# A change to a kernel

A Trainium2 kernel in raw Bass. Each change is traced through the code before it is run; then its result is given, and at the end why.

## The inputs

From the reference program:

~~~python
D_MODEL = 2048
BATCH = 1
SEQ = 512
DEPTH = 1
DEC_BATCH = 8
DEC_SEQ = 16
PAST_LEN = 128
CHUNK = 64
HEAD_DIM = 64
A_HEADS = 16
A_PREV_CHUNKS = 8
A_REL_CLIP = 128
B_Q_HEADS = 16
B_KV_HEADS = 2
B_WINDOW = 128
B_PREV_CHUNKS = B_WINDOW // CHUNK
A_WIDTH = A_HEADS * HEAD_DIM
B_WIDTH = B_Q_HEADS * HEAD_DIM
B_KV_WIDTH = B_KV_HEADS * HEAD_DIM
IN_SPLITS = (A_WIDTH, A_WIDTH, A_WIDTH, B_WIDTH, B_KV_WIDTH, B_KV_WIDTH, D_MODEL, D_MODEL)
IN_COLS = sum(IN_SPLITS)
PEER_HEADS = 8
PEER_KEYS = 128
PEER_EXPERTS = PEER_KEYS * PEER_KEYS
PEER_QDIM = 256
PEER_TOPK = 16
PEER_BLOCK = 128
LN_EPS = 1e-5
DEEPNORM_ALPHA = (2 * DEPTH) ** 0.25
DEEPNORM_BETA = (8 * DEPTH) ** -0.25
kernel_name = "hybrid_chunk_band_attn_peer_streaming_step"
_drawn_inputs = setup_inputs
def setup_inputs(seed: int = 0) -> dict:
    key = jax.random.key(seed)
    ks = jax.random.split(key, 24)
    f32 = jnp.float32
    nrm = lambda k, shape: jax.random.normal(k, shape, dtype=f32)
    la = min(A_PREV_CHUNKS * CHUNK, PAST_LEN)
    lb = min(B_WINDOW, PAST_LEN)
    col_scale = np.ones((IN_COLS,), dtype=np.float32)
    offs = np.cumsum((0,) + IN_SPLITS)
    col_scale[offs[2]:offs[3]] = DEEPNORM_BETA
    col_scale[offs[5]:offs[6]] = DEEPNORM_BETA
    w_in = nrm(ks[4], (D_MODEL, IN_COLS)) * (D_MODEL ** -0.5) * jnp.asarray(col_scale)
    return {
        "x_prompt": nrm(ks[0], (BATCH, SEQ, D_MODEL)),
        "x_sample": nrm(ks[1], (DEC_BATCH, DEC_SEQ, D_MODEL)),
        "cache_a_k": nrm(ks[2], (DEC_BATCH, la, A_HEADS, HEAD_DIM)),
        "cache_a_v": nrm(ks[3], (DEC_BATCH, la, A_HEADS, HEAD_DIM)) * DEEPNORM_BETA,
        "cache_b_k": nrm(ks[5], (DEC_BATCH, lb, B_KV_HEADS, HEAD_DIM)),
        "cache_b_v": nrm(ks[6], (DEC_BATCH, lb, B_KV_HEADS, HEAD_DIM)) * DEEPNORM_BETA,
        "w_in": w_in,
        "rel_bias_table": 0.5 * nrm(ks[7], (A_HEADS, 2 * A_REL_CLIP + 1)),
        "b_sinks": nrm(ks[8], (B_Q_HEADS,)),
        "w_proj_a": nrm(ks[9], (A_WIDTH, D_MODEL)) * (A_WIDTH ** -0.5) * DEEPNORM_BETA,
        "w_proj_b": nrm(ks[10], (B_WIDTH, D_MODEL)) * (B_WIDTH ** -0.5) * DEEPNORM_BETA,
        "w_out": nrm(ks[11], (D_MODEL, D_MODEL)) * (D_MODEL ** -0.5) * DEEPNORM_BETA,
        "ln1_g": 1.0 + 0.05 * nrm(ks[12], (D_MODEL,)),
        "ln1_b": 0.02 * nrm(ks[13], (D_MODEL,)),
        "peer_w_query": nrm(ks[14], (D_MODEL, PEER_HEADS * PEER_QDIM)) * (D_MODEL ** -0.5),
        "peer_sub_keys_1": nrm(ks[15], (PEER_KEYS, PEER_QDIM // 2)) * ((PEER_QDIM // 2) ** -0.5),
        "peer_sub_keys_2": nrm(ks[16], (PEER_KEYS, PEER_QDIM // 2)) * ((PEER_QDIM // 2) ** -0.5),
        "peer_u": nrm(ks[17], (PEER_EXPERTS, D_MODEL)) * (D_MODEL ** -0.5),
        "peer_v": nrm(ks[18], (PEER_EXPERTS, D_MODEL)) * DEEPNORM_BETA,
        "ln2_g": 1.0 + 0.05 * nrm(ks[19], (D_MODEL,)),
        "ln2_b": 0.02 * nrm(ks[20], (D_MODEL,)),
    }
def setup_inputs(seed=0):
    import zlib
    import numpy as np
    out = dict(_drawn_inputs(seed))
    spreads = {}
    factors = {'rel_bias_table': 2.809, 'b_sinks': 4.613, 'ln2_b': 2.874}
    for name, (base, spread) in spreads.items():
        noise = np.random.default_rng([zlib.crc32(name.encode()), seed]).standard_normal(out[name].shape)
        drawn = base * np.exp(spread * noise) if base else spread * noise
        out[name] = __import__('jax').numpy.asarray(drawn.astype(out[name].dtype))
    for name, factor in factors.items():
        out[name] = (out[name] * factor).astype(out[name].dtype)
    return out
~~~

## The kernel

This version passes the check below. Parts that the changes do not touch are left out, as marked.

~~~python
from contextlib import ExitStack
import numpy as np
import concourse.bass as bass
from concourse import mybir
P = 128
D = 2048
KT_N = D // P
SEQ, DEC_B, DEC_T = 512, 8, 16
T = SEQ + DEC_B * DEC_T
N1 = 2 * P
N2 = T - N1
WAVES = ((0, N1), (N1, N2))
HALF = T // 2
NB = T // P
PAST = 128
HD = 64
PAIRS = 8
PH, TOPK, KEYS = 8, 16, 128
EPS = 1e-5
ALPHA = float(2.0 ** 0.25)
SCALE = HD ** -0.5
NEG = -1e30
EG = 4
GROUPS = KEYS // EG
GT = 32
GBLK = N2 // GT
TAIL = 8
EARLY = 5
HELD = 4
N_EARLY = EG * EARLY
PICKS = PH * TOPK
ROWS = 4
FIRST = 12
GATE_UNITS = 2
GATE_Q = N2 // 4
AHEAD = 8
STEP_A_V, STEP_NORM, STEP_B_U, STEP_B_V, STEP_END = (PICKS, 2 * PICKS, 2 * PICKS + ROWS, 3 * PICKS + ROWS,
                                                     4 * PICKS + ROWS)
ROOM_U, ROOM_V, ROOM_MIXED = 7, 6, (6, 5, 5.5, 4.5)
ROOM = (([ROOM_U] * EG + list(ROOM_MIXED) + [ROOM_V] * EG) * EARLY
        + ([ROOM_U] * EG + [ROOM_V] * EG) * (GROUPS - 2 * EARLY))
ROOM = [r - 2 for r in ROOM[:EG]] + ROOM[EG:-3] + [0] * 3
COST, COST_NORM = 2, 12
def deal():
    steps = [[] for _ in ROOM]
    todo = [(n, COST_NORM if n == STEP_NORM else COST) for n in range(FIRST, STEP_END)
            if not STEP_NORM < n < STEP_B_U]
    scale = sum(ROOM) / sum(c for _, c in todo)
# ... lines 49 to 56 left out
STEPS = deal()
STEPS_LAST = max(k for k, s in enumerate(STEPS) if s)
def place(n):
    return n % (ROWS - 1) if n < FIRST else n % ROWS
def arrivals(n):
    if n < FIRST:
        return n // (ROWS - 1) + 1
    before = FIRST // (ROWS - 1) if place(n) < ROWS - 1 else 0
    return before + (n - FIRST) // ROWS + 1 - (place(n) == ROWS - 1 and n > STEP_NORM)
N_QKV, N_GATE, N_PROJ, N_OUT, N_QUERY = 34, 32, 16, 16, 16
U_QKV = 0
U_GATE = U_QKV + N_QKV
U_PROJ = U_GATE + N_GATE
U_OUT = U_PROJ + N_PROJ
U_QUERY = U_OUT + N_OUT
U_PEER = U_QUERY + N_QUERY
UNITS = U_PEER + 2 * EG * GROUPS
U_LATE = U_PEER + N_EARLY
HALVES = (slice(0, D // 2), slice(D // 2, D))
ROW_KB, ROW_QA, ROW_QB = 16, 18, 26
class Own:
    def __init__(self, eng, sem, apart):
        self.eng, self.sem, self.apart, self.n, self.off = eng, sem, apart, 0, 0
    def done(self, ins):
        ins.then_inc(self.sem, 1)
        self.n += 1
    def wait(self):
        self.eng.wait_ge(self.sem, self.off + self.n)
    def wait_apart(self):
        self.wait()
        self.eng.sem_inc(self.apart, 1)
    def enter(self, i, per):
        self.start, self.per = self.n, per
        self.off = i * per
    def leave(self, trips):
        assert self.n - self.start == self.per, (self.n - self.start, self.per)
        self.n, self.off = self.start + self.per * trips, 0
def build(nc, x_t, wstream, u_rows, v_rows, cka, cva, ckb, cvb, rext, negs, bp_b, bs_b, sinks, lnp, lnrow, subk, consts, pt_out, y_out, n_out):
    f32, f32r, u32 = mybir.dt.float32, mybir.dt.float32r, mybir.dt.uint32
    ALU, ACT = mybir.AluOpType, mybir.ActivationFunctionType
    AX = mybir.AxisListType
    ds = bass.ds
    with ExitStack() as ctx:
        def dram(name, shape):
            return nc.dram_tensor(name, shape, f32).ap()
        def sb(name, shape, dt=f32):
            return ctx.enter_context(nc.sbuf_tensor(name, shape, dt))
        def sem(name):
            return ctx.enter_context(nc.semaphore(name))
# ... lines 106 to 112 left out
        raw = [sb(f"w_raw{s}", [P, D]) for s in range(2)]
# ... lines 114 to 121 left out
        R = sb("work", [P, KT_N * T])
# ... lines 123 to 134 left out
        def area(at, n):
            return R[:, at:at + n]
# ... lines 137 to 172 left out
        bn_s, bn_mv, rstd_n = ln_n[:, 0:24].rearrange("p (c s) -> p c s", c=4), ln_n[:, 24:26], ln_n[:, 26:27]
# ... lines 174 to 190 left out
        banks = ctx.enter_context(nc.psum_tensor("banks", [P, 8, 512], f32))
        def acc(s, h):
            return banks[:, 2 * s + h, 0:WAVES[h][1]]
        def cut(ap, h):
            return ap[:, WAVES[h][0]:WAVES[h][0] + WAVES[h][1]]
        nat = banks[:, 4:8, :].rearrange("p b c -> p (b c)")
        PICK_BANKS = (2, 3, 1)
        s_bank = [banks[:, 4, :], banks[:, 5, :]]
        t_bank, o_bank = banks[:, 6, :], banks[:, 7, :]
        ln_parts = [[(lambda k, h=h: Rt[:, k, HALF * h:HALF * h + HALF], slice(HALF * h, HALF * h + HALF),
                      lambda z, h=h: banks[:, 2 * z + h, 0:HALF]) for h in range(2)],
                    [(lambda k: r_acc[:, k, :], slice(0, N2), lambda z: banks[:, 2 * z, 0:N2])]]
        def sc_parts(s):
            return banks[:, 4 + 2 * s, :], banks[:, 5 + 2 * s, 0:P]
        raw_full = [sem(f"raw_full{s}") for s in range(2)]
        raw_half = [[sem(f"raw_half{s}_{h}") for h in range(2)] for s in range(2)]
        half_read, low_first = sem("half_read"), sem("low_first")
        hi_done, hi_late, split_done, unit_done = sem("hi_done"), sem("hi_late"), sem("split_done"), sem("unit_done")
        mv_in = [sem(f"mv_in{q}") for q in range(KT_N // 2)]
        mvh_done, mv_ready = sem("mvh_done"), sem("mv_ready")
        blank_done = sem("blank_done")
        const_in, tab_done = sem("const_in"), sem("tab_done")
        qkv_evac, gate_evac = sem("qkv_evac"), sem("gate_evac")
        qkv_stored = [sem(f"qkv_stored{s}") for s in range(2)]
        gate_stored = [sem(f"gate_stored{s}") for s in range(2)]
# ... lines 216 to 225 left out
        ln = [{n: sem(f"ln{p}_{n}") for n in ("sum", "centered", "squared", "sq_used", "var", "std", "scaled", "out")}
              for p in range(2)]
        y_out_done = sem("y_out_done")
# ... lines 229 to 239 left out
        hb_taken, hb_stored, n_var, n_std, n_ready, n_stored = (
            sem(n) for n in ("hb_taken", "hb_stored", "n_var", "n_std", "n_ready", "n_stored"))
        g_stored = [sem(f"g_stored{w}") for w in range(2)]
        g4_in, gelu_done, w_prod, wwh_done, w_ready, part_done, out_taken, out_evac = (
            sem(n) for n in ("g4_in", "gelu_done", "w_prod", "wwh_done", "w_ready", "part_done", "out_taken", "out_evac"))
        dve_own = sem("dve_own")
        dve_apart, pool_apart = sem("dve_apart"), sem("pool_apart")
        HEADS = [(hh, i) for hh in range(2) for i in range(4)] + [(0, "sample"), (1, "sample")]
        NS = len(HEADS)
        def width(mix, i):
            if i == "sample":
                return 2 * P
            return P * (i + 1) if mix == "a" else P * min(i + 1, 2)
        T_USES = {m: ([("v", 0), ("v", 1)] if m == "a" else [])
                  + [("t", t) for t in range(6)] + [("c", 0)] + [("t", t) for t in range(6, NS)]
                  for m in "ab"}
        T_BASE = {"a": 2, "b": 2 + len(T_USES["a"]) * PAIRS}
        STEP_BASE = {"a": 0, "b": NS * PAIRS}
        Q_BASE, Q_PER = {"a": 0, "b": 16 * (3 * PAIRS + 1)}, {"a": 16 * 3, "b": 16}
        BIAS_BASE = {"a": 0, "b": 16 * 2 * PAIRS}
        def t_use(mix, j, what, extra=0):
            return T_BASE[mix] + j * len(T_USES[mix]) + T_USES[mix].index(what) + extra
        block = ctx.enter_context(nc.Block())
        @block.sync
        def _(sp):
            for s in range(2):
                if s:
                    sp.wait_ge(mv_in[1], 16)
                sp.dma_start(raw[s][:, :], wstream[s]).then_inc(raw_full[s], 16)
            with sp.Fori(1, U_LATE // 2) as i:
                for s in range(2):
                    sp.wait_ge(split_done, 2 * i + s - 1)
                    sp.dma_start(raw[s][:, :], wstream[ds(2 * i + s, 1)].rearrange("a p c -> p (a c)")) \
                        .then_inc(raw_full[s], 16)
            for s in range(2):
                sp.wait_ge(split_done, U_LATE - 1 + s)
                for h, half in enumerate(HALVES):
                    sp.dma_start(raw[s][:, half], wstream[U_LATE + s][:, half]).then_inc(raw_half[s][h], 16)
            with sp.Fori(1, (UNITS - U_LATE) // 2) as i:
                for s in range(2):
                    for h, half in enumerate(HALVES):
                        if h == 0:
                            sp.wait_ge(low_first, 2 * i + s - 1)
                        else:
                            sp.wait_ge(split_done, U_LATE - 1 + 2 * i + s)
                        sp.dma_start(raw[s][:, half], wstream[ds(U_LATE + 2 * i + s, 1), :, half].rearrange("a p c -> p (a c)")) \
                            .then_inc(raw_half[s][h], 16)
            for k in range(KT_N):
                sp.wait_ge(ln[1]["out"], k + 1)
                for (src, cols, out) in ln_parts[1]:
                    sp.dma_start(y_out[k, :, cols], src(k)).then_inc(y_out_done, 16)
            sp.wait_ge(y_out_done, 16 * KT_N)
        @block.gpsimd
        def _(pool):
            def low(s, pair, h):
                part = HALVES[h]
                pool.wait_ge(hi_late, 4 * pair + 2 * s + h + 1)
                pool.tensor_tensor(w_lo[s][:, part], raw[s][:, part], w_hi[s][:, part].bitcast(f32), ALU.subtract) \
                    .then_inc((low_first, split_done)[h], 1)
            def split(s, pair):
                pool.wait_ge(raw_full[s], 16 * pair + 16)
                pool.sem_inc(pool_apart, 1)
                pool.tensor_scalar(w_hi[s][:, :], raw[s][:, :], 1.0, 0.0, ALU.mult, ALU.add).then_inc(hi_done, 1)
                pool.wait_ge(hi_done, 2 * pair + s + 1)
                for c in range(4):
                    part = slice(D // 4 * c, D // 4 * c + D // 4)
                    last = pool.tensor_tensor(w_lo[s][:, part], raw[s][:, part], w_hi[s][:, part].bitcast(f32), ALU.subtract)
                last.then_inc(split_done, 1)
            def split_next(s, pair):
                pool.wait_ge(unit_done, 2 * pair + s - 1)
                split(s, pair)
            for s in range(2):
# ... lines 312 to 315 left out
            def gather(n):
                pick = n - ROWS if n > STEP_NORM else n
                pool.wait_ge(rows_used, n + 2 if n < FIRST + ROWS - 1 else n + 1)
                pool.sem_inc(pool_apart, 1)
                pool.indirect_dma_start(rows_t[place(n)], None, (u_rows, v_rows)[pick // PICKS % 2],
                                        bass.IndirectOffsetOnAxis(ap=idx_all[:, pick:pick + 1], axis=0)) \
                    .then_inc(rows_in[place(n)], 16)
            def norm_row(z, first):
                pool.wait_ge(rows_used, first + z + 1)
                pool.dma_start(rows_t[z], lnrow[z:z + 1, :].to_broadcast([P, D])).then_inc(rows_in[z], 16)
            def norm_store(blk):
                pool.wait_ge(n_ready, blk + 1)
                pool.dma_start(n_out[blk], rows_t[1]).then_inc(n_stored, 16)
            def block_b():
                pool.wait_ge(rows_used, 2 * PICKS + 3)
                pool.wait_ge(hb_stored, 16)
                pool.dma_start(rows_t[2], hb_s).then_inc(rows_in[2], 16)
            def fetch(n):
                if n in (STEP_NORM, STEP_NORM + 1):
                    norm_row(n - STEP_NORM, STEP_NORM)
                elif n == STEP_NORM + 2:
                    block_b()
                elif n in (STEP_END, STEP_END + 1):
                    norm_row(n - STEP_END, STEP_END)
                elif n < STEP_END and n != STEP_NORM + 3:
                    gather(n)
# ... lines 342 to 381 left out
        def _(pe):
            for first in (s_taken, t_taken, o_taken):
                pe.sem_inc(first, 1)
            def k_step(s, k, dst, k_first, k_last, phase):
                if phase is not None and k % 2 == 0:
                    pe.wait_ge(mv_ready, KT_N * phase + k + 2)
                for n, (a, b) in enumerate(((w_hi, mv_hi), (w_hi, mv_lo), (w_lo, mv_hi))):
                    for h in range(2):
                        last = pe.matmul(acc(dst, h), a[s][:, P * k:P * k + P], b[h][:, k, :],
                                         start=(k == k_first and n == 0), stop=(k == k_last and n == 2))
                return last
            def unit(s, n, free, phase):
                pe.wait_ge(split_done, n + 1)
                pe.wait_ge(*free)
                for k in range(KT_N):
                    last = k_step(s, k, s, 0, KT_N - 1, phase)
                last.then_inc(unit_done, 1)
# ... lines 399 to 416 left out
            def transpose_p(mix, j, t):
                w = width(mix, HEADS[t][1])
                pe.wait_ge(p_ready, STEP_BASE[mix] + NS * j + t + 1)
                pe.wait_ge(t_taken, 1 + t_use(mix, j, ("t", t)))
                for c in range(w // P):
                    last = pe.transpose(t_bank[:, P * c:P * c + P], s_sb[t % 2][:, P * c:P * c + P], ident)
                last.then_inc(t_full, 1)
            def cached_scores(mix, j):
                pe.wait_ge(att_c, 32 * j + 32 if mix == "a" else 32 * PAIRS + 32)
                pe.wait_ge(q_both_ready, (PAIRS if mix == "b" else 0) + j + 1)
                pe.wait_ge(t_taken, 1 + t_use(mix, j, ("c", 0)))
                for b in range(DEC_B):
                    last = pe.matmul(t_bank[:, 32 * b:32 * b + 32], ck_t[:, P * b:P * b + P],
                                     q_both[:, b, :, :], start=True, stop=True)
                last.then_inc(t_full, 1)
# ... lines 432 to 451 left out
            def transpose_v(first, use, src=v_t):
                pe.wait_ge(t_taken, 1 + use)
                for b in (range(4) if first else (4,)):
                    last = pe.transpose(t_bank[:, P * (b % 4):P * (b % 4) + P], src[:, P * b:P * b + P], ident)
                last.then_inc(t_full, 1)
            def attention_pair(mix, j):
                first = U_GATE + 2 * (j + (PAIRS if mix == "b" else 0))
                k_steps = [(s, k) for s in range(2) for k in range(KT_N)]
                def gemm(n):
                    for _ in range(n):
                        s, k = k_steps.pop(0)
                        if k == 0:
                            pe.wait_ge(split_done, first + s + 1)
                            pe.wait_ge(gate_evac, first - U_GATE + s + 1)
                        last = k_step(s, k, s, 0, KT_N - 1, None)
                        if k == KT_N - 1:
                            last.then_inc(unit_done, 1)
# ... lines 469 to 496 left out
            with pe.Fori(0, N_PROJ // 2) as i:
                for s in range(2):
                    m = 2 * i + s
                    pe.wait_ge(split_done, U_PROJ + m + 1)
                    for z in range(2):
                        pe.wait_ge(z_taken, 2 * m + z + 1)
# ... lines 503 to 505 left out
            with pe.Fori(0, N_OUT // 2) as i:
                for s in range(2):
                    unit(s, U_OUT + 2 * i + s, (r_done, 2 * i + s + 1), 2)
            def layer_norm(q):
                for (src, cols, out) in ln_parts[q]:
                    last = pe.matmul(out(0), ones, psum if q else lsum[:, cols], start=True, stop=True)
                last.then_inc(ln[q]["sum"], 1)
                for k in range(KT_N):
                    pe.wait_ge(ln[q]["squared"], k + 1)
                    for (src, cols, out) in ln_parts[q]:
                        last = pe.matmul(out(1), ones, sq_t[k % 2][:, cols], start=(k == 0), stop=(k == KT_N - 1))
                    last.then_inc(ln[q]["sq_used"], 1)
            pe.wait_ge(lsum_done, 1 + N_OUT)
            layer_norm(0)
            def key_scores(s, c):
                pe.wait_ge(q_evac, c + 3)
                pe.wait_ge(sc_taken, c + 1)
                four, one = sc_parts(s)
                for b in range(NB):
                    out = four[:, P * b:P * b + P] if b < 4 else one
                    last = pe.matmul(out, qe[s][:, P * b:P * b + P], subkt[:, KEYS * s:KEYS * s + KEYS],
                                     start=True, stop=True)
                last.then_inc(sc_full, 1)
            with pe.Fori(0, N_QUERY // 2) as i:
                unit(0, U_QUERY + 2 * i, (q_evac, 2 * i + 1), 3)
                pe.wait_ge(split_done, U_QUERY + 2 * i + 2)
                pe.wait_ge(q_evac, 2 * i + 2)
                for k in range(KT_N):
# ... lines 534 to 538 left out
            def act_step(s, k, bank):
                for n, (a, b) in enumerate(((w_hi, mv_hi), (w_hi, mv_lo), (w_lo, mv_hi))):
                    last = pe.matmul(banks[:, bank, 0:N2], a[s][:, P * k:P * k + P], b[1][:, k, :],
                                     start=(k == 0 and n == 0), stop=(k == KT_N - 1 and n == 2))
                if k == KT_N - 1:
                    last.then_inc(unit_done, 1)
                return last
            pe.wait_ge(sc_taken, 2 + N_QUERY)
            pe.wait_ge(q_evac, 2 + N_QUERY)
            def tail_units(lo, hi):
                for n in range(lo, hi):
                    pe.wait_ge(split_done, U_PEER + n + 1)
                    if n >= 2:
                        pe.wait_ge(gelu_done, n - 1)
                    for k in range(KT_N):
                        act_step(n % 2, k, n % 2)
            def natural(blk):
                for k in range(KT_N):
                    for n, part in enumerate((mv_hi, mv_lo)):
                        last = pe.matmul(nat[:, P * k:P * k + P], part[0][:, k, P * blk:P * blk + P].bitcast(f32), ident,
                                         start=(n == 0), stop=(n == 1))
                last.then_inc(nat_ready, 1)
# ... lines 561 to 574 left out
            with pe.Fori(0, GATE_Q // 32) as i:
                for q in range(32):
                    for k in range(GATE_UNITS * q, GATE_UNITS * q + GATE_UNITS):
                        s, n = k // KT_N % 2, TAIL + 2 * GATE_UNITS * i + k // KT_N
                        if k % KT_N == 0:
                            pe.wait_ge(split_done, U_PEER + n + 1)
                            pe.wait_ge(gelu_done, n - 1)
                        act_step(s, k % KT_N, s)
# ... lines 583 to 591 left out
            def out_units(q, first, z):
                def part(v, d, e):
                    for n, (a, b) in enumerate(((w_hi, ww_hi), (w_hi, ww_lo), (w_lo, ww_hi))):
                        at = P * (EG * d + e)
                        last = pe.matmul(banks[:, d, 0:N2], a[v % 2][:, at:at + P], b[z][:, e, :],
                                         start=(e == 0 and n == 0), stop=(e == EG - 1 and n == 2))
                    if e == EG - 1:
                        last.then_inc(unit_done if d == 3 else part_done, 1)
                first_low = first - U_LATE + 1
                pe.wait_ge(low_first, first_low)
                pe.wait_ge(w_ready, 4 * q + EG - 2 + 3)
                for d in range(3):
                    if z:
                        pe.wait_ge(out_taken, 16 * q + d + 1)
                    if d == 2:
                        pe.wait_ge(split_done, first + 1)
                    for e in range(EG - 1):
                        part(0, d, e)
# ... lines 610 to 612 left out
                if z:
                    pe.wait_ge(out_taken, 16 * q + 4)
                for e in range(EG):
                    part(0, 3, e)
                for v in range(1, EG):
                    pe.wait_ge(low_first, first_low + v)
                    for d in range(4):
                        if d == 2:
                            pe.wait_ge(split_done, first + v + 1)
                        pe.wait_ge(out_taken, 16 * q + 4 * v + d + 1)
                        for e in range(EG):
                            part(v, d, e)
            def late_group(q, first):
                for e in range(EG):
                    pe.wait_ge(low_first, first - U_LATE + e + 1)
                    pe.wait_ge(out_taken, 16 * q + e + 1)
                    for k in range(KT_N):
                        if k == KT_N // 2:
                            pe.wait_ge(split_done, first + e + 1)
                        last = act_step(e % 2, k, e)
                        if k == KT_N // 2 - 1:
                            last.then_inc(half_read, 1)
                out_units(q, first + EG, 0)
# ... lines 636 to 644 left out
        def _(act):
# ... lines 646 to 648 left out
            def copy_high(k):
                for h in range(2):
                    last = act.activation(mv_hi[h][:, k, :], cut(Rt[:, k, :], h), ACT.Copy)
                last.then_inc(mvh_done, 1)
            def evacuate(dst, z):
                for h in range(2):
                    last = act.activation(cut(dst, h), acc(z, h), ACT.Copy)
                return last
# ... lines 657 to 659 left out
                def load(q):
                    act.dma_start(Rt[:, 2 * q:2 * q + 2, :], src[2 * q:2 * q + 2].rearrange("k p t -> p k t")) \
                        .then_inc(mv_in[q], 16)
# ... lines 663 to 690 left out
            def evacuate_qkv(i):
                for s in range(2):
                    act.wait_ge(unit_done, 2 * i + s + 1)
                    act.wait_ge(qkv_stored[s], 16 + 16 * i)
                    evacuate(ev[s], s).then_inc(qkv_evac, 1)
                    act.wait_ge(qkv_evac, 2 * i + s + 3)
                    act.dma_start(pt_out[ds(2 * i + s, 1)].rearrange("a p t -> p (a t)"), ev[s]) \
                        .then_inc(qkv_stored[s], 16)
# ... lines 699 to 706 left out
            def gate_evacuate(n, s, trip):
                act.wait_ge(unit_done, U_GATE + n + 1)
                act.wait_ge(gate_stored[s], 16 + 16 * trip)
                evacuate(ev[s], s).then_inc(gate_evac, 1)
                act.wait_ge(gate_evac, n + 3)
                act.dma_start(g_s[ds(n, 1)].rearrange("a p t -> p (a t)"), ev[s]).then_inc(gate_stored[s], 16)
            def take(mix, j, what):
                kind, t = what
# ... lines 715 to 725 left out
                act.activation(dst, src, ACT.Copy).then_inc(t_taken, 1)
            def attention_pair(mix, j, pair):
                def load(dst, src, into):
                    act.dma_start(dst, src).then_inc(into, 16)
                def row(src, r):
                    return src[ds(r, 1)].rearrange("a p t -> p (a t)")
# ... lines 732 to 762 left out
                act.wait_ge(o_taken, 1 + STEP_BASE[mix] + NS * j + NS)
                act.dma_start(y_s[ds(pair, 1)].rearrange("a p t -> p (a t)"), y_t).then_inc(y_stored, 16)
                gate_evacuate(2 * pair + 1, 1, pair)
            act.sem_inc(gate_evac, 2)
# ... lines 767 to 784 left out
            with act.Fori(0, N_PROJ // 2) as i:
                for s in range(2):
                    m = 2 * i + s
                    act.wait_ge(msum_done, m + 1)
                    act.dma_start(gate_t[s].rearrange("p (a t) -> p a t", a=2),
                                  g_s[ds(2 * m, 2)].rearrange("a p t -> p a t")).then_inc(gate_in[s], 16)
                    act.wait_ge(gate_in[s], 16 * i + 16)
                    act.activation(gate_t[s], gate_t[s], ACT.Sigmoid).then_inc(sig_done, 1)
# ... lines 793 to 796 left out
            with act.Fori(0, N_OUT // 2) as i:
                for s in range(2):
                    act.wait_ge(r_done, 2 * i + s + 1)
                    act.dma_start(x_res[s], x_t[ds(2 * i + s, 1)].rearrange("a p t -> p (a t)")).then_inc(x_in[s], 16)
            def layer_norm(q, finish):
                for k in range(KT_N):
                    act.wait_ge(ln[q]["centered"], k + 1)
                    if k >= 2:
                        act.wait_ge(ln[q]["sq_used"], k - 1)
                    for (src, cols, out) in ln_parts[q]:
                        last = act.activation(sq_t[k % 2][:, cols], src(k), ACT.Square)
                    last.then_inc(ln[q]["squared"], 1)
                act.wait_ge(ln[q]["var"], 1)
                act.activation(rstd_t[:, 0:(T, N2)[q]], rstd_t[:, 0:(T, N2)[q]], ACT.Sqrt).then_inc(ln[q]["std"], 1)
                if q == 0:
                    act.sem_inc(q_evac, 2)
                for k in range(KT_N):
                    act.wait_ge(ln[q]["scaled"], k + 1)
                    finish(k, lnt[:, KT_N * (2 * q + 1) + k:KT_N * (2 * q + 1) + k + 1])
            act.wait_ge(const_in, 64)
            def shift_high(k, shift):
                for h in range(2):
                    last = act.activation(mv_hi[h][:, k, :], cut(Rt[:, k, :], h), ACT.Identity, bias=shift)
                last.then_inc(mvh_done, 1)
# ... lines 821 to 833 left out
            def early_activation(n, s, trip):
                act.wait_ge(unit_done, U_PEER + n + 1)
                act.wait_ge(act_stored[s], 16 * trip)
                act.activation(act_t[s], banks[:, s, 0:N2], ACT.Gelu).then_inc(gelu_done, 1)
                act.wait_ge(gelu_done, n + 1)
                act.dma_start(a_s[ds(n, 1)].rearrange("a p t -> p (a t)"), act_t[s]).then_inc(act_stored[s], 16)
            act.wait_ge(nat_ready, 1)
            act.activation(hb_t, nat, ACT.Copy).then_inc(hb_taken, 1)
# ... lines 842 to 854 left out
            act.wait_ge(picks_taken, 3)
            def gate_rows(q):
                act.wait_ge(oh_ready, q + 1)
                for t in range(4):
                    tok = 4 * q + t
                    last = act.activation(oh_g[:, 4 * (q % 2) + t, :], oh1[:, 4 * (q % AHEAD) + t, :].bitcast(f32), ACT.Copy,
                                          scale=pick_t[0][:, tok:tok + 1])
                last.then_inc(oh_gated, 1)
            def split_high(s, pair, h):
                act.wait_ge(raw_half[s][h], 16 * pair + 16)
                act.activation(w_hi[s][:, HALVES[h]], raw[s][:, HALVES[h]], ACT.Copy).then_inc(hi_late, 1)
            act.sem_inc(g_evac, 2)
            early = TAIL
            for q in range(2):
                gate_rows(q)
            for q in range(GATE_Q):
                blk, w, qq = q // 8, q // 8 % 2, q % 8
                act.wait_ge(g_full, q + 3)
                if qq == 0:
# ... lines 874 to 880 left out
                    early += 1
                    if early >= N_EARLY - 1:
                        for h in range(2):
                            split_high((early - 1) % 2, 0, h)
                if qq == 7:
                    act.wait_ge(g_evac, q + 3)
                    act.dma_start(G_s[:, :, blk, :, :].rearrange("g p e t -> p g (e t)"),
                                  g_buf[w].rearrange("p (g e) t -> p g (e t)", e=EG)).then_inc(g_stored[w], 16)
            assert early == N_EARLY
            for w in range(2):
                act.wait_ge(g_stored[w], 16 + 16 * (GBLK // 2))
                act.wait_ge(act_stored[w], 16 * (N_EARLY // 2))
            def load_gates(g, q):
                act.wait_ge(w_prod, 1 + 4 * q)
                act.dma_start(G4.rearrange("p b e t -> p (b e t)"),
                              G_s[g].rearrange("p b e t -> p (b e t)")).then_inc(g4_in, 16)
            def high_part(q, e, z, src):
                act.wait_ge(w_prod, 1 + 4 * q + e + 1)
                act.activation(ww_hi[z][:, e, :], src, ACT.Copy).then_inc(wwh_done, 1)
            def load_acts(i):
                act.wait_ge(w_ready, 8 * i + 2)
                for e in range(EG):
                    act.dma_start(act_t[e], a_s[EG * i + e]).then_inc(act_in[e], 16)
            def act_units(g, q, first):
                for e in range(EG):
                    act.wait_ge(half_read, 4 * (g - EARLY) + e + 1)
                    split_high(e % 2, (first - U_LATE) // 2 + 1 + e // 2, 0)
                    act.wait_ge(unit_done, first + e + 1)
                    act.activation(banks[:, e, 0:N2], banks[:, e, 0:N2], ACT.Gelu).then_inc(gelu_done, 1)
                    split_high(e % 2, (first - U_LATE) // 2 + 1 + e // 2, 1)
                    high_part(q, e, 0, banks[:, e, 0:N2])
            def take_part(q, v, d):
                act.wait_ge(out_evac, 16 * q + 4 * v + d + 1)
                act.activation(part_t[:, N2 * d:N2 * d + N2], banks[:, d, 0:N2], ACT.Copy).then_inc(out_taken, 1)
            def act_n_gelu_pass():
                act.activation(act_n, act_n, ACT.Gelu).then_inc(act_n_gelu, 1)
            def serve(k):
                for n in STEPS[k]:
                    if n == STEP_A_V or n == STEP_B_V:
                        act.wait_ge(act_n_ready, 1 if n == STEP_A_V else 2)
                        act_n_gelu_pass()
                    if n == STEP_NORM:
                        act.wait_ge(n_var, 1)
                        act.activation(rstd_n, rstd_n, ACT.Sqrt).then_inc(n_std, 1)
                if k == STEPS_LAST + 1:
                    act.wait_ge(n_var, 2)
                    act.activation(rstd_n, rstd_n, ACT.Sqrt).then_inc(n_std, 1)
            def act_unit(g, q, first, e, k):
                serve(k)
                act.wait_ge(half_read, 4 * (g - EARLY) + e + 1)
                split_high(e % 2, (first - U_LATE) // 2 + 1 + e // 2, 0)
                act.wait_ge(unit_done, first + e + 1)
                act.activation(banks[:, e, 0:N2], banks[:, e, 0:N2], ACT.Gelu).then_inc(gelu_done, 1)
                split_high(e % 2, (first - U_LATE) // 2 + 1 + e // 2, 1)
                high_part(q, e, 0, banks[:, e, 0:N2])
                if k < EG:
                    act.activation(r_acc[:, EG * k:EG * k + EG, :], mv_hi[1][:, EG * k:EG * k + EG, :].bitcast(f32), ACT.Copy,
                                   scale=ALPHA).then_inc(acc_high, 1)
            def out_unit(q, first, v, k):
                serve(k)
                for d in range(3):
                    act.wait_ge(part_done, 12 * q + 3 * v + d + 1)
                    take_part(q, v, d)
                    if d == 1 and k + 2 < len(STEPS):
                        split_high(v % 2, (first - U_LATE) // 2 + 1 + v // 2, 0)
                act.wait_ge(unit_done, first + v + 1)
                take_part(q, v, 3)
                if k + 2 < len(STEPS):
                    split_high(v % 2, (first - U_LATE) // 2 + 1 + v // 2, 1)
            act.sem_inc(out_taken, 4)
            load_gates(EARLY, 0)
            load_acts(0)
            for i in range(EARLY):
                first, q, k = U_LATE + 12 * i, 2 * i + 1, 12 * i
                for e in range(EG):
                    act_unit(EARLY + i, 2 * i, first, e, k + e)
                load_gates(i, q)
                for v in range(EG):
                    if v >= 2:
# ... lines 960 to 975 left out
            def shift_y(k, shift):
                for (src, cols, out) in ln_parts[1]:
                    last = act.activation(src(k), src(k), ACT.Identity, bias=shift)
                last.then_inc(ln[1]["out"], 1)
            layer_norm(1, shift_y)
        @block.vector
        def _(dve):
# ... lines 983 to 985 left out
            dve.sem_inc(y_stored, 16)
            def split_low(phase, free=None):
                for k in range(KT_N):
                    dve.wait_ge(mvh_done, KT_N * phase + k + 1)
                    if k == 0 and free is not None:
                        dve.sem_inc(free, 2)
                    for h in range(2):
                        last = dve.tensor_tensor(mv_lo[h][:, k, :], cut(Rt[:, k, :], h), mv_hi[h][:, k, :].bitcast(f32),
                                                 ALU.subtract)
                    last.then_inc(mv_ready, 1)
# ... lines 996 to 1025 left out
            def soft_out(mix, j, t):
                w = width(mix, HEADS[t][1])
                dve.wait_ge(e_ready, STEP_BASE[mix] + NS * j + t + 1)
                total = rsum[t % 2]
                if mix == "b":
                    own.done(dve.tensor_tensor(den[t % 2], rsum[t % 2], esink[t % 2], ALU.add))
                    own.wait()
                    total = den[t % 2]
                own.done(dve.reciprocal(rden[t % 2], total))
                own.wait()
                dve.tensor_scalar(s_sb[t % 2][:, 0:w], s_sb[t % 2][:, 0:w], rden[t % 2], None, ALU.mult) \
                    .then_inc(p_ready, 1)
            def out_take(mix, j, t, pair):
                hh, i = HEADS[t]
                rows, at = slice(HD * hh, HD * hh + HD), 0 if i == "sample" else P * (i + 1)
                if t == 0:
                    dve.wait_ge(y_stored, 16 + 16 * pair)
                dve.wait_ge(o_full, STEP_BASE[mix] + NS * j + t + 1)
                dve.tensor_copy(y_t[rows, at:at + P], o_bank[rows, 0:P]).then_inc(o_taken, 1)
# ... lines 1045 to 1067 left out
            with dve.Fori(0, N_PROJ // 2) as i:
                for s in range(2):
# ... lines 1070 to 1080 left out
                    dve.wait_ge(z_taken, 2 * m + 4)
                    dve.tensor_tensor(R[:, ds(T * m, T)], ga, gb, ALU.add).then_inc(msum_done, 1)
            split_low(2, r_done)
            own.done(dve.memset(lsum, 0.0))
            with dve.Fori(0, N_OUT // 2) as i:
                for s in range(2):
                    m = 2 * i + s
                    dve.wait_ge(lsum_done, 1 + m)
                    dve.wait_ge(x_in[s], 16 * i + 16)
                    dve.wait_ge(unit_done, U_OUT + m + 1)
                    for h in range(2):
                        last = dve.scalar_tensor_tensor(R[:, ds(T * m + WAVES[h][0], WAVES[h][1])], cut(x_res[s], h), ALPHA,
                                                        acc(s, h), ALU.mult, ALU.add)
                    last.then_inc(r_done, 1)
                    dve.wait_ge(r_done, m + 3)
                    dve.tensor_tensor(lsum, lsum, R[:, ds(T * m, T)], ALU.add).then_inc(lsum_done, 1)
            def layer_norm(q, between=None):
                wide = [(cols, [out(z) for z in range(2)]) for (src, cols, out) in ln_parts[q]]
                dve.wait_ge(ln[q]["sum"], 1)
                for cols, out in wide:
                    last = dve.tensor_scalar(mean_t[:, cols], out[0], 1.0 / D, None, ALU.mult)
                own.done(last)
                own.wait()
                parts = ln_parts[q] if q else [(lambda k: Rt[:, k, :], slice(0, T), None)]
                for k in range(KT_N):
                    for (src, cols, _) in parts:
                        last = dve.tensor_tensor(src(k), src(k), mean_t[:, cols], ALU.subtract)
                    last.then_inc(ln[q]["centered"], 1)
                if between:
                    between()
                dve.wait_ge(ln[q]["sq_used"], KT_N)
                for cols, out in wide:
                    last = dve.tensor_scalar(rstd_t[:, cols], out[1], 1.0 / D, EPS, ALU.mult, ALU.add)
                last.then_inc(ln[q]["var"], 1)
                dve.wait_ge(ln[q]["std"], 1)
                own.done(dve.reciprocal(rstd_t[:, cols], rstd_t[:, cols]) if q else dve.reciprocal(rstd_t, rstd_t))
                own.wait()
                dve.wait_ge(ln[q]["centered"], KT_N)
                for k in range(KT_N):
                    for (src, cols, _) in parts:
                        last = dve.scalar_tensor_tensor(src(k), src(k), lnt[:, 2 * KT_N * q + k:2 * KT_N * q + k + 1],
                                                        rstd_t[:, cols], ALU.mult, ALU.mult)
                    last.then_inc(ln[q]["scaled"], 1)
                    if q == 0 and k:
                        split_shifted(k - 1)
            def split_shifted(k):
                dve.wait_ge(mvh_done, KT_N * 3 + k + 1)
                for h in range(2):
                    last = dve.scalar_tensor_tensor(mv_lo[h][:, k, :], cut(Rt[:, k, :], h), lnt[:, KT_N + k:KT_N + k + 1],
                                                    mv_hi[h][:, k, :].bitcast(f32), ALU.add, ALU.subtract)
                last.then_inc(mv_ready, 1)
# ... lines 1132 to 1216 left out
            def gather_step(n):
                rows = rows_t[place(n)]
                pick = n - ROWS if n > STEP_NORM else n
                dve.wait_ge(rows_in[place(n)], 16 * arrivals(n))
                if pick // PICKS % 2 == 0:
                    ins = dve.tensor_tensor_reduce(rows, rows, nat, 1.0, 0.0, ALU.mult, ALU.add, act_n[:, pick % PICKS:pick % PICKS + 1])
                else:
                    dve.wait_ge(rows_used, n + ROWS)
                    ins = dve.scalar_tensor_tensor(nat, rows, act_n[:, pick % PICKS:pick % PICKS + 1], nat, ALU.mult, ALU.add)
                ins.then_inc(rows_used, 1)
# ... lines 1227 to 1240 left out
            def product(act, e):
                a3 = act.rearrange("p (b t) -> p b t", b=GBLK)
                dve.tensor_tensor(a3, a3, G4[:, :, e, :], ALU.mult).then_inc(w_prod, 1)
            def low_part(q, e, z, act):
                dve.wait_ge(wwh_done, 4 * q + e + 1)
                dve.tensor_tensor(ww_lo[z][:, e, :], act, ww_hi[z][:, e, :].bitcast(f32), ALU.subtract) \
                    .then_inc(w_ready, 1)
            def add_out(q, v, first, sums=False, parts=range(4)):
                for d in parts:
                    dt = 4 * v + d
                    dve.wait_ge(out_taken, 16 * q + dt + 5)
                    dve.tensor_tensor(r_acc[:, dt, :], r_acc[:, dt, :], part_t[:, N2 * d:N2 * d + N2], ALU.add) \
                        .then_inc(out_evac, 1)
# ... lines 1254 to 1260 left out
            def weights(blk, n):
                dve.wait_ge(rows_used, n + ROWS)
                dve.sem_inc(act_n_ready, 1)
                own.done(dve.tensor_scalar(nat, nat, ALPHA, None, ALU.mult))
                dve.wait_ge(act_n_gelu, blk + 1)
                own.done(dve.tensor_tensor(act_n, act_n, gate_n[blk], ALU.mult))
                own.wait()
            def norm_stats(blk, n):
                dve.wait_ge(rows_used, n + ROWS)
                for c in range(4):
                    last = dve.bn_stats(bn_s[:, c, :], nat[:, 512 * c:512 * c + 512])
                own.done(last)
                own.wait()
                own.done(dve.bn_aggr(bn_mv, ln_n[:, 0:24]))
                own.wait()
                dve.tensor_scalar(rstd_n, bn_mv[:, 1:2], 1.0, EPS, ALU.mult, ALU.add).then_inc(n_var, 1)
            def norm_out(blk, n):
                dve.wait_ge(n_std, blk + 1)
                own.done(dve.reciprocal(rstd_n, rstd_n))
                own.wait()
                dve.wait_ge(rows_in[0], 16 * arrivals(n))
                own.done(dve.scalar_tensor_tensor(rows_t[0], nat, bn_mv[:, 0:1], rows_t[0], ALU.subtract, ALU.mult))
                own.wait()
                dve.wait_ge(rows_in[1], 16 * arrivals(n + 1))
                dve.scalar_tensor_tensor(rows_t[1], rows_t[0], rstd_n, rows_t[1], ALU.mult, ALU.add).then_inc(n_ready, 1)
            def block_change():
                norm_stats(0, STEP_NORM)
                norm_out(0, STEP_NORM)
                dve.wait_ge(rows_in[2], 16 * arrivals(STEP_NORM + 2))
                own.done(dve.tensor_copy(nat, rows_t[2]))
                own.wait()
                dve.wait_ge(n_ready, 1)
                dve.sem_inc(rows_used, ROWS)
            def steps(k, lo=0, hi=None):
                for n in STEPS[k][lo:hi]:
                    if n == STEP_NORM:
                        block_change()
                        continue
                    if n == STEP_A_V or n == STEP_B_V:
                        weights(n // PICKS // 2, n)
                    gather_step(n)
                if k == STEPS_LAST + 1 and lo == 0:
                    norm_stats(1, STEP_END)
                    norm_out(1, STEP_END)
            def acc_low(e):
                at = slice(EG * e, EG * e + EG)
                dve.wait_ge(acc_high, e + 1)
                own.done(dve.scalar_tensor_tensor(r_acc[:, at, :], mv_lo[1][:, at, :].bitcast(f32), ALPHA, r_acc[:, at, :],
                                                  ALU.mult, ALU.add))
            def act_units(g, q, k):
                for e in range(EG):
                    bank = banks[:, e, 0:N2]
                    if e == 0:
# ... lines 1314 to 1324 left out
            def early_product(i, e):
                dve.wait_ge(act_in[e], 16 * i + 16)
                product(act_t[e], e)
# ... lines 1328 to 1360 left out
def kernel(**inputs):
# ... lines 1362 to 1369 left out
    def units(w):
        rows, cols = w.shape
        return w.reshape(rows // P, P, cols // P, P).transpose(2, 1, 0, 3).reshape(cols // P, P, rows)
# ... lines 1373 to 1403 left out
    consts = np.concatenate([np.eye(P), np.ones((P, P)), np.tile(np.arange(P), (P, 1)), bmask], 1).astype(f)
    sinks = np.tile(a["b_sinks"][order][None], (P, 1))
# ... lines 1406 to 1410 left out
    for name, arr in (("x_t", x_t), ("wstream", ws), ("u_rows", a["peer_u"]), ("v_rows", a["peer_v"]), ("cka", cka), ("cva", cva), ("ckb", ckb), ("cvb", cvb),
# ... lines 1412 to 1414 left out
        args.append(nc.dram_tensor("in_" + name, arr.shape, _mybir.dt.from_np(arr.dtype), kind="ExternalInput").ap())
    args.append(nc.dram_tensor("out_p", (N_QKV, P, T), _mybir.dt.float32, kind="ExternalOutput").ap())
    args.append(nc.dram_tensor("out_y", (KT_N, P, N2), _mybir.dt.float32, kind="ExternalOutput").ap())
    args.append(nc.dram_tensor("out_n", (2, P, D), _mybir.dt.float32, kind="ExternalOutput").ap())
# ... lines 1419 to 1422 left out
    y = np.concatenate([n[1], np.asarray(r["out_y"]).reshape(D, N2).T], 0)
    def heads(lo, n):
        return np.ascontiguousarray(p[lo:lo + n].reshape(n * P, T).T).reshape(T, n * 2, HD)
    k_a, v_a, k_b, v_b = heads(0, 8), heads(8, 8), heads(16, 1), heads(17, 1)
# ... lines 1427 to 1432 left out
~~~

## The check

Each version is built for the chip and then run in the instruction-level simulator with its race detector on. The run must end, and the outputs must be finite and agree with the reference within bounds. A version can fail by a data race, a semaphore race, a deadlock, NaN or inf, wrong values, a read of memory that it has not written, or a refusal by the build. The simulator fills memory that was never written with NaN and refuses most reads of bytes that still belong to an earlier tile.

## Change 1, to the kernel above

~~~diff
--- before.py
+++ after.py
@@ -203,7 +203,7 @@
         def sc_parts(s):
             return banks[:, 4 + 2 * s, :], banks[:, 5 + 2 * s, 0:P]
         raw_full = [sem(f"raw_full{s}") for s in range(2)]
-        raw_half = [[sem(f"raw_half{s}_{h}") for h in range(2)] for s in range(2)]
+        raw_late = [sem(f"raw_late{s}") for s in range(2)]
         half_read, low_first = sem("half_read"), sem("low_first")
         hi_done, hi_late, split_done, unit_done = sem("hi_done"), sem("hi_late"), sem("split_done"), sem("unit_done")
         mv_in = [sem(f"mv_in{q}") for q in range(KT_N // 2)]
@@ -273,22 +273,12 @@
                         .then_inc(raw_full[s], 16)
             for s in range(2):
                 sp.wait_ge(split_done, U_LATE - 1 + s)
-                for h, half in enumerate(HALVES):
-                    sp.dma_start(raw[s][:, half], wstream[U_LATE + s][:, half]).then_inc(raw_half[s][h], 16)
+                sp.dma_start(raw[s][:, :], wstream[U_LATE + s]).then_inc(raw_late[s], 16)
             with sp.Fori(1, (UNITS - U_LATE) // 2) as i:
                 for s in range(2):
-                    for h, half in enumerate(HALVES):
-                        if h == 0:
-                            sp.wait_ge(low_first, 2 * i + s - 1)
-                        else:
-                            sp.wait_ge(split_done, U_LATE - 1 + 2 * i + s)
-                        sp.dma_start(raw[s][:, half], wstream[ds(U_LATE + 2 * i + s, 1), :, half].rearrange("a p c -> p (a c)")) \
-                            .then_inc(raw_half[s][h], 16)
-            for k in range(KT_N):
-                sp.wait_ge(ln[1]["out"], k + 1)
-                for (src, cols, out) in ln_parts[1]:
-                    sp.dma_start(y_out[k, :, cols], src(k)).then_inc(y_out_done, 16)
-            sp.wait_ge(y_out_done, 16 * KT_N)
+                    sp.wait_ge(split_done, U_LATE - 1 + 2 * i + s)
+                    sp.dma_start(raw[s][:, :], wstream[ds(U_LATE + 2 * i + s, 1)].rearrange("a p c -> p (a c)")) \
+                        .then_inc(raw_late[s], 16)
         @block.gpsimd
         def _(pool):
             def low(s, pair, h):
@@ -861,7 +851,7 @@
                                           scale=pick_t[0][:, tok:tok + 1])
                 last.then_inc(oh_gated, 1)
             def split_high(s, pair, h):
-                act.wait_ge(raw_half[s][h], 16 * pair + 16)
+                act.wait_ge(raw_late[s], 16 * pair + 16)
                 act.activation(w_hi[s][:, HALVES[h]], raw[s][:, HALVES[h]], ACT.Copy).then_inc(hi_late, 1)
             act.sem_inc(g_evac, 2)
             early = TAIL
~~~

### Trace

1. The hunks, in order.
 - Hunk 1 replaces four semaphores `raw_half[s][h]` by two, `raw_late[s]`.
 - Hunk 2, in the SP program, replaces the two half loads per late unit by one whole load of `raw[s]`, on `raw_late[s]`. It drops the waits on `low_first`. It also deletes the closing loop over `KT_N`: the waits on `ln[1]["out"]`, the stores into `y_out`, the increments of `y_out_done` and the final wait on it.
 - Hunk 3, in `split_high` on ACT, waits for `raw_late[s]` where it waited for `raw_half[s][h]`.

2. Names. Every printed use of `raw_half` is changed: the declaration, the two loads and `split_high`. `low` on Pool waits for `hi_late`, not `raw_half`. Some bodies are left out, and nothing is concluded about them. `y_out_done` stays declared and is now unused, which costs only a semaphore.

3. Shapes of the new loads. `raw[s]` is `[P, D]`. `wstream[U_LATE + s]` has the form of `wstream[s]` in the first load. `wstream[ds(U_LATE + 2 * i + s, 1)].rearrange("a p c -> p (a c)")` has the form of the early loop. Source and destination are both 128 by 2048 fp32, and the issuer is still SP. Nothing grows in SBUF.

4. Counts of `raw_late`. U_PEER is 34+32+16+16+16 = 114, N_EARLY is 20, U_LATE is 134, UNITS is 114+256 = 370. The late units number 236, so 118 per slot: one load before the loop and `Fori(1, 118)` for i = 1 to 117. Each load adds 16. `split_high` waits for `16 * pair + 16`: pair 0 needs 16, pair 59 needs 960, pair 117 needs 1888, which is the final total. Both halves of a pair wait for the same value, and a wait does not consume it. The counts match.

5. Can two loads on one `raw_late[s]` be in flight together, so that a wait is met by the wrong increments? The load for i = 1, s = 0 waits for `split_done` at 134 - 1 + 2 = 135, that is, unit 134 split in full. That increment comes from `low(0, 0, 1)`, which waited for `hi_late`, which ACT raised after its wait for `raw_late[0]` at 16. So load 0 has landed in full before load 1 is issued. The same chain holds at i = 60 (253) and i = 117, s = 1 (134 - 1 + 235 = 368, unit 367 split). Each slot has one load in flight, as the Trainium skill's DMA page asks when it says one semaphore per in-flight slot.

6. Is the lower half of `raw[s]` still read when the new load overwrites it? Its readers are ACT in `split_high(s, pair, 0)` and Pool in `low(s, pair, 0)`. The ACT read raised `hi_late`, and Pool waits for the cumulative count `4 * pair + 2 * s + h + 1` before the h = 1 part, so a count of 2 for pair 0 covers both ACT reads. The Pool read of h = 0 comes before the h = 1 instruction, and only the latter raises `split_done`. With every core on its own 16 partitions, the skill's GPSIMD page says a core starts instruction N+1 once it finishes its share of N; and completion of N+1 requires all eight cores done. So `split_done` for h = 1 follows every core's read of h = 0. The lost `low_first` wait is covered, provided Pool calls h = 0 before h = 1; those calls are left out.

7. Does the later start of the lower half close a cycle? In `act_unit`, ACT waits for `half_read`, then calls `split_high(.., 0)` for the unit two ahead. It now waits for a load that needs `split_done` of the current unit m. That needs `hi_late` of m's upper half, which ACT issued two units earlier, and Pool's `low`. Previously ACT's next wait, `unit_done` of m, already needed the same `split_done`, since PE waits for it at `k == KT_N // 2`. Between the two lies only the `split_high` itself. No dependence on something behind this wait appears there.

8. The same in `out_unit`. After `d == 1`, ACT asks for the lower half of unit m+2, so it needs `split_done` of m. Its next item is `part_done` for d = 2, and PE waits for `split_done, first + v + 1` before d = 2. So ACT was already bound to that count, and `take_part` for d = 0 and 1 is issued before it. Pool's gathers between the lows depend on `rows_used` from DVE; DVE could not have obtained `out_taken` for d = 2 earlier either. The overlap shrinks, but no cycle is seen. Pool's interleaving is left out.

9. At the first late units, the early path calls `split_high((early - 1) % 2, 0, h)` for both h once `early >= N_EARLY - 1`, that is, for early = 19 (slot 0) and 20 (slot 1). The load for slot 0 waits for `split_done` at 133, slot 1 for 134; both come from the ordinary `split`. This runs as before, with one wait value for both halves.

10. The deleted loop. Which instruction writes `y_out` now? The deleted lines were `sp.wait_ge(ln[1]["out"], k + 1)` and `sp.dma_start(y_out[k, :, cols], src(k))`, for k = 0 to 15, each carrying `[P, N2]` with N2 = 384. The added lines of hunk 2 store nothing to DRAM. ACT's `shift_y` writes `src(k)`, which is `r_acc[:, k, :]` in SBUF, and raises `ln[1]["out"]`; nothing printed waits for that semaphore any longer. The other outputs have their own stores: `pt_out` in `evacuate_qkv`, `n_out` in `norm_store`.

11. What does the host do with it? `out_y` is declared as an `ExternalOutput` of `(KT_N, P, N2)`, and `y = np.concatenate([n[1], np.asarray(r["out_y"]).reshape(D, N2).T], 0)` takes all of it. So 384 tokens of the result come from DRAM that no printed instruction writes. The simulator fills such memory with NaN, and the outputs must be finite. No device instruction reads `y_out`, so the run itself is not stopped by a read of unwritten bytes; the fault is seen in the output.

12. Does the missing end wait cause anything sooner? SP ends after its last load; ACT, DVE and PE reach the second layer norm through their own semaphores, and none waits for `y_out_done` in printed lines. The run can end.

13. Weighing. The merged load closes on `split_done`, on the cumulative `hi_late` and on the ACT order; a cycle through Pool's unprinted order is only a small possibility. The loss of the `y_out` store is certain on every schedule. The forecast is a run that ends, with NaN throughout `out_y`. Should that buffer instead hold finite filler, the values would be wrong.

Verdict before the run: it produces NaN or inf (chance of passing: 3 in 100).

### Result

The version produced NaN or inf.

~~~text
output 0 (1, 512, 2048): relative error nan (under 2e-2 is asked for); farthest at (0, 128, 0): nan for -0.4805762469768524; 786432 of 1048576 elements are not finite
output 1 (8, 16, 2048): relative error 1.458e-06 (under 2e-2 is asked for); farthest at (7, 2, 77): 4.190560340881348 for 4.190570831298828
output 2 (1, 512, 16, 64): relative error 4.413e-07 (under 2e-2 is asked for); farthest at (0, 87, 14, 59): -2.2907986640930176 for -2.290801525115967
output 3 (1, 512, 16, 64): relative error 4.422e-07 (under 2e-2 is asked for); farthest at (0, 445, 7, 19): -1.1815358400344849 for -1.1815378665924072
output 4 (1, 128, 2, 64): relative error 4.412e-07 (under 2e-2 is asked for); farthest at (0, 49, 0, 3): -0.4263521730899811 for -0.4263497591018677
output 5 (1, 128, 2, 64): relative error 4.448e-07 (under 2e-2 is asked for); farthest at (0, 86, 1, 49): -2.048396587371826 for -2.048398733139038
output 6 (8, 16, 16, 64): relative error 4.422e-07 (under 2e-2 is asked for); farthest at (7, 3, 11, 58): 1.7097285985946655 for 1.7097313404083252
output 7 (8, 16, 16, 64): relative error 4.419e-07 (under 2e-2 is asked for); farthest at (2, 6, 1, 55): 0.5879566669464111 for 0.5879582166671753
output 8 (8, 16, 2, 64): relative error 4.386e-07 (under 2e-2 is asked for); farthest at (5, 9, 1, 25): 0.2336246520280838 for 0.2336222529411316
output 9 (8, 16, 2, 64): relative error 4.399e-07 (under 2e-2 is asked for); farthest at (5, 5, 1, 8): -0.8370926380157471 for -0.8370912075042725
~~~

## Trying a fix

Steps 10 and 11 found this fault: 786432 non-finite elements are 16 x 128 x 384, the whole of `y_out`, and (0, 128, 0) is its first token, after the 128 rows of `n[1]`. The repair must restore the stores and the closing wait in the SP program.

~~~diff
--- before.py
+++ after.py
@@ -280,4 +280,9 @@
                     sp.dma_start(raw[s][:, :], wstream[ds(U_LATE + 2 * i + s, 1)].rearrange("a p c -> p (a c)")) \
                         .then_inc(raw_late[s], 16)
+            for k in range(KT_N):
+                sp.wait_ge(ln[1]["out"], k + 1)
+                for (src, cols, out) in ln_parts[1]:
+                    sp.dma_start(y_out[k, :, cols], src(k)).then_inc(y_out_done, 16)
+            sp.wait_ge(y_out_done, 16 * KT_N)
         @block.gpsimd
         def _(pool):
~~~

Each of the 16 stores waits for its `shift_y` count, and together they fill all 384 columns of every `y_out` slice. `ln_parts[1]` has one part, so `y_out_done` ends at 16 * 16 = 256, as awaited. The merged loads already ran to the end with every other output accurate, and the restored stores follow them on SP. The remaining risk is a wrong value in the large part that NaN had hidden, which is small. Chance of passing: 96 in 100.

The patched version passed the check.

The pass confirms that the fault was the missing store: the patch cures it by storing `r_acc` to `y_out` behind the `ln[1]["out"]` waits. The merged loads' values now reach a checked output and agree, under the simulator's schedule; the patched version was not run on a chip. The stores and the closing wait came back together, so the pass does not show what the wait alone contributes. The stores need not be issued from SP, as the text before the patch has it: another engine's DMA queue behind the same `ln[1]["out"]` waits could write `y_out` too. Of the change, the patch gives up only the loop's removal. The merged loads stay, so a lower half still waits for `split_done` instead of `low_first`.

## Why change 1 failed

The deciding rule comes from the code and the check: an external output must be written by the program, and the simulator fills memory that was never written with NaN. Before the change, SP's closing loop kept this rule: it waited for each `shift_y` count, stored that slice, and waited for all stores at the end. On a chip `y_out` would likewise never receive the result and would hold whatever its memory held; not run.

The trace in hindsight. The forecast before the first run was right, and steps 10 and 11 decided it. The counts in step 4 (118 loads per slot, final total 1888) and the `split_done` values in step 5 recount correctly. Steps 6, 7 and 8 depend on Pool's call order for `low` and its gathers, which is left out; steps 6 and 8 say so. Both runs ended, so no deadlock arose in the simulator. The values that the late units computed were hidden in the first run, because they reach DRAM only through `y_out`; the patched version showed them within bounds. Step 13's alternative of finite filler did not occur.

To carry over. When a change removes lines, list every store among them and find what now writes each external output that the host reads.
